# A change to a kernel

A Trainium2 kernel in raw Bass. Each change is traced through the code before it is run; then its result is given, and at the end why.

## The inputs

From the reference program:

~~~python
D_MODEL = 1024
BATCH = 1
SEQ = 1024
DEPTH = 2
N_MIXERS = 2
N_SWA_LAYERS = (DEPTH + 1) // 2
N_DIFF_LAYERS = DEPTH // 2
HEAD_DIM = 64
QBLK = 128
SWA_HEADS = D_MODEL // HEAD_DIM
SWA_KV_HEADS = SWA_HEADS // 4
SWA_GROUP = SWA_HEADS // SWA_KV_HEADS
WINDOW = 128
KBLK = QBLK + 2 * WINDOW
SWA_QKV_WIDTH = (SWA_HEADS + 2 * SWA_KV_HEADS) * HEAD_DIM
DIFF_HEADS = D_MODEL // (2 * HEAD_DIM)
DIFF_VDIM = 2 * HEAD_DIM
DIFF_QKV_WIDTH = 2 * DIFF_HEADS * HEAD_DIM * 2 + DIFF_HEADS * DIFF_VDIM
N_GROUPS = 4
EXPERTS_PER_GROUP = 8
N_EXPERTS = N_GROUPS * EXPERTS_PER_GROUP
TOP_K = 2
D_EXPERT = D_MODEL // 2
MOE_BLK = 128
NORM_EPS = 1e-6
SUBLN_EPS = 1e-5
kernel_name = "hybrid_swa_diffattn_hmoe_encoder"
_drawn_inputs = setup_inputs
def setup_inputs(seed: int = 0) -> dict:
    key = jax.random.key(seed)
    ks = jax.random.split(key, 20)
    f32 = jnp.float32
    nrm = lambda k, shape, scale: jax.random.normal(k, shape, f32) * scale
    return {
        "x": jax.random.normal(ks[0], (BATCH, SEQ, D_MODEL), f32),
        "norm_mix": 1.0 + nrm(ks[1], (DEPTH, D_MODEL), 0.02),
        "norm_ffn": 1.0 + nrm(ks[2], (DEPTH, D_MODEL), 0.02),
        "swa_w_qkv": nrm(ks[3], (N_SWA_LAYERS, D_MODEL, SWA_QKV_WIDTH), D_MODEL ** -0.5),
        "swa_w_o": nrm(ks[4], (N_SWA_LAYERS, SWA_HEADS * HEAD_DIM, D_MODEL), (SWA_HEADS * HEAD_DIM) ** -0.5),
        "swa_sink": nrm(ks[5], (N_SWA_LAYERS, SWA_HEADS), 0.5),
        "diff_w_qkv": nrm(ks[6], (N_DIFF_LAYERS, D_MODEL, DIFF_QKV_WIDTH), D_MODEL ** -0.5),
        "diff_w_o": nrm(ks[7], (N_DIFF_LAYERS, DIFF_HEADS * DIFF_VDIM, D_MODEL), (DIFF_HEADS * DIFF_VDIM) ** -0.5),
        "diff_lambda": nrm(ks[8], (N_DIFF_LAYERS, 4, HEAD_DIM), 0.1),
        "diff_subln": 1.0 + nrm(ks[9], (N_DIFF_LAYERS, DIFF_VDIM), 0.02),
        "moe_w_group": nrm(ks[10], (DEPTH, D_MODEL, N_GROUPS), D_MODEL ** -0.5),
        "moe_b_group": nrm(ks[11], (DEPTH, N_GROUPS), 0.01),
        "moe_w_router": nrm(ks[12], (DEPTH, D_MODEL, N_EXPERTS), D_MODEL ** -0.5),
        "moe_b_router": nrm(ks[13], (DEPTH, N_EXPERTS), 0.01),
        "moe_w_gate": nrm(ks[14], (DEPTH, N_EXPERTS, D_MODEL, D_EXPERT), D_MODEL ** -0.5),
        "moe_w_up": nrm(ks[15], (DEPTH, N_EXPERTS, D_MODEL, D_EXPERT), D_MODEL ** -0.5),
        "moe_w_down": nrm(ks[16], (DEPTH, N_EXPERTS, D_EXPERT, D_MODEL), D_EXPERT ** -0.5),
        "final_norm": 1.0 + nrm(ks[17], (D_MODEL,), 0.02),
    }
def setup_inputs(seed=0):
    import zlib
    import numpy as np
    out = dict(_drawn_inputs(seed))
    spreads = {}
    factors = {}
    for name, (base, spread) in spreads.items():
        noise = np.random.default_rng([zlib.crc32(name.encode()), seed]).standard_normal(out[name].shape)
        drawn = base * np.exp(spread * noise) if base else spread * noise
        out[name] = jnp.asarray(drawn.astype(out[name].dtype))
    for name, factor in factors.items():
        out[name] = (out[name] * factor).astype(out[name].dtype)
    return out
~~~

## The kernel

This version passes the check below. Parts that the changes do not touch are left out, as marked.

~~~python
import math
from contextlib import ExitStack
import concourse.bass as bass
from concourse import mybir
F32 = mybir.dt.float32
F32R = mybir.dt.float32r
I32 = mybir.dt.int32
ALU = mybir.AluOpType
ACT = mybir.ActivationFunctionType
AX = mybir.AxisListType.X
P = 128
T = 1024
D = 1024
NT = T // P
KD = D // P
HALF = 512
HEAD = 64
Q_SCALE = HEAD ** -0.5
NORM_EPS = 1e-6
SUBLN_EPS = 1e-5
MASKED = -1e30
HALVES = (slice(0, 64), slice(64, 128))
GROUPS = 4
PER_GROUP = 8
EXPERTS = GROUPS * PER_GROUP
HIDDEN = 512
KH = HIDDEN // P
TOP_K = 2
CAP = 96
SPARE = T * TOP_K // CAP
ROWS = EXPERTS + SPARE
COLS = ROWS + 2
STEPS = T // CAP
PIECE = KD * HIDDEN // 2
EARLY = 4
class Step:
    def __init__(self, eng, sem, base=0):
        self.eng, self.sem, self.base, self.n = eng, sem, base, 0
    def __call__(self, instruction):
        self.n += 1
        instruction.then_inc(self.sem, 1)
        self.eng.wait_ge(self.sem, self.base + self.n)
def wait_count(eng, sem, count):
    if not (isinstance(count, int) and count == 0):
        eng.wait_ge(sem, count)
def wait_apart(eng, sem, count, passed):
    eng.wait_ge(sem, count)
    eng.sem_inc(passed, 1)
class Trunk:
    def __init__(self, nc, stack):
        self.nc, self.stack, self.used = nc, stack, []
    def sem(self, name):
        handle = self.nc.alloc_semaphore(name=name)
        self.used.append(handle)
        return handle
    def lasting_sem(self, name):
        return self.nc.alloc_semaphore(name=name)
    def clear_semaphores(self):
        numbers = sorted(h.num for h in self.used)
        spans = []
        for n in numbers:
            if spans and spans[-1][1] == n:
# ... lines 63 to 69 stand in the diff
                    pool.sem_clear(range(a, b))
        for h in self.used:
            self.nc.release_semaphore(h)
        self.used = []
def setup(t):
    nc = t.nc
    keep = t.stack.enter_context
    t.x = keep(nc.sbuf_tensor("x_res", [P, NT, D], F32))
    t.ident = keep(nc.sbuf_tensor("ident", [P, P], F32))
    t.zero_col = keep(nc.sbuf_tensor("zero_col", [P, 1], F32))
    t.eps_col = keep(nc.sbuf_tensor("eps_col", [P, 1], F32))
    t.weight = keep(nc.sbuf_tensor("choice_weight", [P, 2, NT], F32))
    t.router = Router(t, keep)
    t.out_slot = keep(nc.sbuf_tensor("choice_slot", [P, 2 * NT], I32))
    t.shared = keep(nc.sbuf_tensor("shared", [P, 3 * 4 * 3 * P], F32))
    t.first_back = [t.shared[:, i * D:(i + 1) * D] for i in range(EARLY)]
    t.first_gathered = [t.lasting_sem(f"first_back_{i}") for i in range(EARLY)]
    t.first_count = [0] * EARLY
    made = t.sem("const_made")
    with nc.Block() as block:
        @block.gpsimd
        def _(pool):
            pool.memset(t.ident[:, :], 0.0).then_inc(made, 1)
            pool.memset(t.zero_col[:, :], 0.0)
            pool.memset(t.eps_col[:, :], NORM_EPS)
            pool.wait_ge(made, 1)
            pool.affine_select(out=t.ident[:, :], in_=t.ident[:, :], compare_op=ALU.not_equal, fill=1.0,
                               base=0, pattern=[[-1, P]], channel_multiplier=1).then_inc(made, 1)
class Router:
    def __init__(self, t, keep):
        sb = lambda what, *shape: keep(t.nc.sbuf_tensor(f"router_{what}", [P, *shape], F32))
        self.w, self.b, self.gain = sb("w", KD, GROUPS + EXPERTS), sb("b", GROUPS + EXPERTS), sb("gain", KD)
        self.loaded = t.lasting_sem("router_loaded")
    def load(self, sp, args, i):
        cut = GROUPS
        by_block = lambda a: a.rearrange("(k p) n -> p k n", p=P)
        sp.dma_start(self.w[:, :, 0:cut], by_block(args["moe_w_group"][i])).then_inc(self.loaded, 16)
        sp.dma_start(self.w[:, :, cut:], by_block(args["moe_w_router"][i])).then_inc(self.loaded, 16)
        sp.dma_start(self.b[:, 0:cut], args["moe_b_group"][i].unsqueeze(0).broadcast_to((P, GROUPS))).then_inc(self.loaded, 16)
        sp.dma_start(self.b[:, cut:], args["moe_b_router"][i].unsqueeze(0).broadcast_to((P, EXPERTS))).then_inc(self.loaded, 16)
        sp.dma_start(self.gain[:, :], args["norm_ffn"][i].rearrange("(k p) -> p k", p=P),
                     allow_slow_non_contiguous=True).then_inc(self.loaded, 16)
class Resident:
    def complete(self, eng, tt):
        pass
    def add(self, dve, tt):
        pass
class Loaded(Resident):
    def __init__(self, t, x_rows):
        self.t, self.x_rows = t, x_rows
        self.loaded = [t.sem(f"x_loaded_{i}") for i in range(NT // 2)]
    def load(self, sp):
        for i, loaded in enumerate(self.loaded):
            sp.dma_start(self.t.x[:, 2 * i:2 * i + 2, :], self.x_rows[2 * i * P:2 * (i + 1) * P, :]
                         .rearrange("(a p) n -> p a n", p=P)).then_inc(loaded, 16)
    def complete(self, eng, tt):
        eng.wait_ge(self.loaded[tt // 2], 16)
def gather_back(t, pool, m, into, landed):
    tt, c = divmod(m, 2)
    pool.indirect_dma_start(out=into, out_offset=None, in_=t.dram[1],
                            in_offset=bass.IndirectOffsetOnAxis(t.out_slot[:, c * NT + tt:c * NT + tt + 1], 0)).then_inc(landed, 16)
class Combined:
    def __init__(self, t, name, more=()):
        self.t, self.buffers = t, t.first_back + list(more)
        self.gathered = t.first_gathered + [t.sem(f"{name}_back_{i}") for i in range(len(more))]
        self.base = list(t.first_count) + [0] * len(more)
        for i in range(EARLY):
            t.first_count[i] += 2 * NT // len(self.buffers)
        self.added = t.sem(f"{name}_added")
    def gather(self, pool):
        bufs = len(self.buffers)
        for m in range(EARLY, 2 * NT):
            if m >= bufs:
                pool.wait_ge(self.added, m - bufs + 1)
            gather_back(self.t, pool, m, self.buffers[m % bufs], self.gathered[m % bufs])
    def add(self, dve, tt):
        bufs = len(self.buffers)
        for c in range(TOP_K):
            m = 2 * tt + c
# ... lines 149 to 176 left out
        at = tt % self.tiles_T
# ... lines 178 to 274 left out
        at = 0
# ... lines 276 to 366 left out
def windowed_attention(t, gain, w_qkv, w_o, sink, x_rows, args):
# ... lines 368 to 374 left out
    before = [sum(tiles[:i]) for i in range(NT)]
    TILES = sum(tiles)
    with ExitStack() as ctx:
# ... lines 378 to 409 left out
        v_turned, v_rows_ready = t.sem("a0_v_turned"), t.sem("a0_v_rows_ready")
# ... lines 411 to 416 left out
        with nc.Block() as block:
            @block.sync
# ... lines 419 to 431 left out
            @block.gpsimd
# ... lines 433 to 438 left out
            @block.scalar
# ... lines 440 to 491 left out
            @block.vector
            def _(dve):
# ... lines 494 to 514 left out
                def group(g, last_group):
                    own = Step(dve, dve_own, OWN * g)
                    own(dve.tensor_copy(sink4[:, :], sinks[:, bass.ds(g * QH, QH)]))
                    def value_rows(b):
# ... lines 519 to 522 left out
                        last.then_inc(v_rows_ready, 1)
# ... lines 524 to 598 left out
            @block.tensor
            def _(pe):
                def group(g, first_group):
# ... lines 602 to 607 left out
                    def head_scores(i):
                        n = 8 * g + i
                        a, b = blocks[i]
                        if i == 0:
                            pe.wait_ge(parts_ready, 6 * g + 4)
                        if i == 3:
                            pe.wait_ge(parts_ready, 6 * g + 6)
                        for h in range(QH):
                            if i >= 1:
                                pe.wait_ge(biased, 4 * (n - 1) + h + 1)
                            for k_part in (k_hi, k_lo):
                                last = pe.matmul(S[:, h, 0:tiles[i] * P], q_parts[:, h, i * P:(i + 1) * P],
                                                 k_part[:, a * P:(b + 1) * P], start=(k_part is k_hi), stop=(k_part is k_lo))
                            last.then_inc(scores, 1)
# ... lines 622 to 647 left out
                    for o in range(6):
# ... lines 649 to 652 left out
                        if o == 4:
                            head_scores(0)
                            value_rows(0)
                    head_scores(1)
                    value_rows(1)
                    for i in range(NT):
                        if i + 2 < NT:
                            head_scores(i + 2)
                        if i == 0:
                            pe.wait_ge(v_rows_ready, 2 * g + 2)
                        product(i)
                group(0, True)
                with pe.Fori(1, KV) as g:
                    group(g, False)
                for tt in range(NT):
                    out_proj.tensor(pe, tt)
def route(t, name, gain, layer, moe):
    nc = t.nc
    NL = GROUPS + EXPERTS
    PAD = EXPERTS // 2
    PARTS = ((0, NT // 2), (NT // 2, NT))
    with ExitStack() as ctx:
        sb = lambda *a: ctx.enter_context(nc.sbuf_tensor(*a))
        ps = lambda *a: ctx.enter_context(nc.psum_tensor(*a))
        turn_banks = ps(f"{name}_T", [P, 4, HALF], F32)
        L_ps = ps(f"{name}_L", [P, 2, HALF], F32)
        turned = lambda tt: turn_banks[:, 2 * (tt % 2):2 * (tt % 2) + 2, :].rearrange("p b (k n) -> p (b k) n", k=4)
        R_ps = ps(f"{name}_R", [P, HALF], F32)
        C_ps = ps(f"{name}_C", [P, HALF], F32)
        table_ps, owner_ps = L_ps[0:CAP, 0, 0:2 * COLS], L_ps[0:1, 1, 0:P]
        BUFS, router = 4, t.router
        gain_b = sb(f"{name}_gain", [P, D], F32)
        junk = sb(f"{name}_junk", [P, D], F32)
        hn = sb(f"{name}_rows", [P, BUFS, D], F32)
        xT = sb(f"{name}_xT", [P, 2, KD, P], F32)
        ssq, rms, rstd = (sb(f"{name}_{what}", [P, NT], F32) for what in ("ssq", "rms", "rstd"))
        w_sb = sb(f"{name}_w", [P, KD, NL], F32)
        lT = moe.xg[0:NL, 0:T]
        lg = sb(f"{name}_lg", [P, NT, NL], F32)
        below = sb(f"{name}_below", [P, P], F32)
        ones = sb(f"{name}_ones", [P, P], F32)
        below_r, ones_r = sb(f"{name}_below_r", [P, P], F32R), sb(f"{name}_ones_r", [P, P], F32R)
        count_i = sb(f"{name}_count_i", [P, CAP], I32)
        count_up = sb(f"{name}_count_up", [P, CAP], F32)
        count_dn = sb(f"{name}_count_dn", [P, CAP], F32)
        at_i, tile_i = sb(f"{name}_at_i", [P, 1], I32), sb(f"{name}_tile_i", [P, 2, NT], I32)
        at = sb(f"{name}_at", [P, 1], F32)
        tile = sb(f"{name}_tile", [P, 2 * NT], F32)
        in_lo = lambda a, n: moe.lo[1][:, a:a + 2 * NT * n].rearrange("p (c n) -> p c n", n=n)
        place_hot, token_hot = in_lo(0, CAP), in_lo(2 * NT * CAP, 2 * COLS)
        row_hot = junk[:, 0:2 * NT * COLS].rearrange("p (c n) -> p c n", n=COLS)
        listed = sb(f"{name}_listed", [CAP, COLS], F32)
        v = lambda what, *shape: sb(f"{name}_{what}", [P, *shape], F32)
        gm, gh, gs = v("gm", NT), v("gh", NT, GROUPS), v("gs", NT, GROUPS)
        gd, gsum, pg = v("gd", NT, GROUPS), v("gsum", NT), v("pg", NT)
        le = v("le", NT, EXPERTS)
        top = v("top", 2, NT)
        seen = v("seen", NT, EXPERTS)
        code = v("code", 2, NT)
        hot = v("hot", 2, NT * EXPERTS)
        hots = sb(f"{name}_hots", [P, NT + 1, EXPERTS], F32R)
        diff, ex, den = v("diff", NT), v("ex", NT), v("den", NT)
        pick = v("pick", 2, NT * EXPERTS)
        place, extra0, more = v("place", 2 * NT), v("extra0", 2 * NT), v("more", 2 * NT)
        over = v("over", EXPERTS * STEPS)
        runs, first = v("runs", 2, PAD + EXPERTS), v("first", EXPERTS)
        stepped = v("stepped", 2 * NT * STEPS)
        expert, row, slot_of_row = (v(what, 2 * NT) for what in ("expert", "row", "slot_of_row"))
        owner_cmp, owner = v("owner_cmp", EXPERTS), v("owner", 1)
        steps_of = v("steps_of", STEPS)
        s = lambda what: t.sem(f"{name}_{what}")
        made, fixed = s("made"), s("fixed")
        gain_loaded, squared, rms_ready, inverted, rows_ready = (s(n) for n in
                                                                 ("gain_loaded", "squared", "rms", "inverted", "rows_ready"))
        x_turned, xT_ready, logits_done, lT_ready, lg_done = (s(n) for n in
                                                              ("x_turned", "xT_ready", "logits_done", "lT_ready", "lg_done"))
        w_scaled = s("w_scaled")
        rows_stored = [s(f"rows_stored_{i}") for i in range(BUFS)]
        own_s, act_in, act_out = s("own"), s("act_in"), s("act_out")
# ... lines 732 to 738 stand in the diff
                for piece in range(2):
                    moe.load(sp, 0, piece, 0)
                for tt in range(NT):
                    sp.wait_ge(rows_ready, tt + 1)
                    sp.dma_start(moe.hn_rows[tt * P:(tt + 1) * P, :], hn[:, tt % BUFS, :]).then_inc(rows_stored[tt % BUFS], 16)
                for w in range(1, 3):
                    for piece in range(2):
                        moe.load(sp, w, piece, 0)
                for stored in rows_stored:
                    sp.wait_ge(stored, 16 * NT // BUFS)
            @block.gpsimd
            def _(pool):
                pool.memset(ones[:, :], 1.0).then_inc(made, 1)
                pool.iota(count_i[:, :], pattern=[[1, CAP]], base=0, channel_multiplier=0).then_inc(made, 1)
                pool.iota(at_i[:, :], pattern=[[0, 1]], base=0, channel_multiplier=1).then_inc(made, 1)
                pool.iota(tile_i[:, :, :], pattern=[[0, 2], [1, NT]], base=0, channel_multiplier=0).then_inc(made, 1)
                pool.wait_ge(made, 1)
                pool.affine_select(out=below[:, :], in_=ones[:, :], compare_op=ALU.is_gt, fill=0.0, base=0,
                                   pattern=[[1, P]], channel_multiplier=-1).then_inc(made, 1)
                for stored in rows_stored:
                    pool.wait_ge(stored, 16 * NT // BUFS)
                pool.wait_ge(table_ready, 1)
                moe.gather(pool, moe.table[:, 0:1])
            @block.scalar
            def _(act):
                def logits_out(part):
                    a, b = PARTS[part]
                    act.wait_ge(logits_done, b)
                    act.copy(lT[:, a * P:b * P], L_ps[0:NL, part, :]).then_inc(lT_ready, 1)
                for tt in range(NT):
                    if tt:
                        act.wait_ge(squared, tt)
                    act.activation(junk[:, :], t.x[:, tt, :], ACT.Square, bias=t.zero_col[:, :],
                                   accum_out=ssq[:, tt:tt + 1]).then_inc(squared, 1)
                    if tt == PARTS[1][0] + 1:
                        logits_out(0)
                    act.wait_ge(x_turned, tt + 1)
                    if tt >= 2:
                        act.wait_ge(logits_done, tt - 1)
                    act.copy(xT[:, tt % 2, :, :], turned(tt)).then_inc(xT_ready, 1)
                    act.wait_ge(squared, tt + 1)
                    act.activation(rms[:, tt:tt + 1], ssq[:, tt:tt + 1], ACT.Sqrt, bias=t.eps_col[:, :],
                                   scale=1.0 / D).then_inc(rms_ready, 1)
                logits_out(1)
                act.wait_ge(act_in, 2)
                act.activation(gd[:, :, :], gd[:, :, :], ACT.Exp, bias=t.zero_col[:, :]).then_inc(act_out, 1)
                act.wait_ge(act_in, 3)
                act.activation(ex[:, :], diff[:, :], ACT.Exp, bias=t.zero_col[:, :]).then_inc(act_out, 1)
                for w in range(2):
                    for piece in range(2):
                        act.wait_ge(moe.raw_loaded[w][piece], 16)
                        moe.high_part(act, w, piece)
            @block.tensor
            def _(pe):
                def turn(tt):
                    if tt >= 2:
                        pe.wait_ge(xT_ready, tt - 1)
                    for k in range(KD):
                        last = pe.transpose(turn_banks[:, 2 * (tt % 2) + k // 4, k % 4 * P:(k % 4 + 1) * P],
                                            t.x[:, tt, k * P:(k + 1) * P], t.ident[:, :])
                    last.then_inc(x_turned, 1)
                def logits(tt):
                    part, at = divmod(tt, NT // 2)
                    pe.wait_ge(xT_ready, tt + 1)
                    for k in range(KD):
                        last = pe.matmul(L_ps[0:NL, part, at * P:(at + 1) * P], w_sb[:, k, :], xT[:, tt % 2, k, :],
                                         start=(k == 0), stop=(k == KD - 1))
                    last.then_inc(logits_done, 1)
                def by_token(part):
                    pe.wait_ge(lT_ready, part + 1)
                    if part:
                        pe.wait_ge(act_in, part)
                    for tt in range(*PARTS[part]):
                        last = pe.transpose(R_ps[:, tt * NL:(tt + 1) * NL], lT[:, tt * P:(tt + 1) * P], t.ident[0:NL, 0:NL])
                    last.then_inc(lg_done, 1)
                def counts(part):
                    a, b = PARTS[part]
                    pe.wait_ge(hot_ready, part + 1)
                    last = NT + 1 if part == 0 else b
# ... lines 818 to 844 left out
            @block.vector
# ... lines 846 to 977 left out
def differential_attention(t, gain, w_qkv, w_o, lam, subln, lambda_init, x_rows, args):
# ... lines 979 to 983 left out
    with ExitStack() as ctx:
# ... lines 985 to 1016 left out
        vT_ready, v_turned, v_rows_ready = (t.sem(f"a1_{n}") for n in ("vT_ready", "v_turned", "v_rows_ready"))
# ... lines 1018 to 1023 left out
        with nc.Block() as block:
            @block.sync
# ... lines 1026 to 1037 left out
            @block.gpsimd
# ... lines 1039 to 1044 left out
            @block.scalar
            def _(act):
# ... lines 1047 to 1049 left out
                def head(h, last_head):
# ... lines 1051 to 1064 left out
                    for o in range(6):
# ... lines 1066 to 1077 left out
                        else:
                            act.copy(vT[:, cols], out).then_inc(vT_ready, 1)
                            act.wait_ge(v_turned, 2 * h + n + 1)
                            act.copy(v_rows[:, 4 * n:4 * n + 4, :], TB[:, n, :].rearrange("p (a b) -> p a b", b=VD))\
                               .then_inc(v_rows_ready, 1)
# ... lines 1083 to 1115 left out
            @block.vector
# ... lines 1117 to 1176 left out
                                                                scalar=Q_SCALE, in1=q_parts[part, c, cols].bitcast(F32),
                                                                op0=ALU.mult, op1=ALU.subtract)
                            elif j == 1:
                                for there in HALVES:
                                    last = dve.tensor_tensor(k_lo[there, c, cols], out[part],
                                                             k_hi[part, c, cols].bitcast(F32), ALU.subtract)
                        if j < 2:
                            last.then_inc(parts_ready, 1)
                        if n == 1 and j < 2 and not last_head:
                            projections.low_part(dve, h + 1, j)
                        if o == 4:
                            biased_scores(0)
                            mix(0)
                    for i in range(NT):
                        if i + 1 < NT:
                            biased_scores(i + 1)
                        if i >= 2:
                            head_out(i - 2)
                        if i > 0:
                            mix(i)
                        if i == 4 and not last_head:
                            projections.low_part(dve, h + 1, 2)
                    head_out(NT - 2)
                    head_out(NT - 1)
                    own(dve.tensor_scalar(bias[:, :], bias[:, :], 2.0 ** (-8.0 / HEADS), None, ALU.mult))
                    assert own.n == OWN
                with dve.Fori(0, HEADS - 1) as h:
                    head(h, False)
                head(HEADS - 1, True)
                own = Step(dve, prep, prepared)
                dve.wait_ge(rms_out, 1)
                own(dve.reciprocal(o_rstd[:, :, :], o_rms[:, :, :]))
                def scale(tt):
                    dve.tensor_tensor(o_rows[:, tt, :, :], o_rows[:, tt, :, :],
                                      o_rstd[:, tt, :].unsqueeze(2).broadcast_to((P, HEADS, VD)), ALU.mult).then_inc(scaled, 1)
                def o_part(tt):
                    for b in range(2):
                        dve.wait_ge(out_proj.o_hi_done, 2 * tt + b + 1)
                        part = slice(b * HALF, (b + 1) * HALF)
                        dve.scalar_tensor_tensor(out=out_proj.o_lo[:, tt % 2, part], in0=TB[:, b, :], scalar=sub_g[:, :],
                                                 in1=out_proj.o_hi[:, tt % 2, part].bitcast(F32),
                                                 op0=ALU.mult, op1=ALU.subtract).then_inc(out_proj.o_lo_done, 1)
                scale(0)
                scale(1)
                o_part(0)
                for tt in range(NT):
                    if tt + 2 < NT:
                        scale(tt + 2)
                    if tt + 1 < NT:
                        o_part(tt + 1)
                    out_proj.vector(dve, tt)
            @block.tensor
            def _(pe):
                def head(h, first_head):
                    def value_rows(b):
                        pe.wait_ge(vT_ready, 2 * h + b + 1)
                        for a in range(4):
                            last = pe.transpose(TB[:, b, a * P:(a + 1) * P], vT[:, (4 * b + a) * P:(4 * b + a + 1) * P],
                                                t.ident[:, :])
                        last.then_inc(v_turned, 1)
                    def head_scores(i):
                        n = NT * h + i
                        for c in range(2):
                            if i >= 1:
                                pe.wait_ge(biased, 2 * (n - 1) + c + 1)
                            for b in range(2):
                                for k_part in (k_hi, k_lo):
                                    last = pe.matmul(S[:, 2 * c + b, :], q_parts[:, c, i * P:(i + 1) * P],
                                                     k_part[:, c, b * HALF:(b + 1) * HALF],
                                                     start=(k_part is k_hi), stop=(k_part is k_lo))
                            last.then_inc(scores, 1)
                    def product(i):
                        n = NT * h + i
                        pe.wait_ge(mixed_ready, n + 1)
                        for b in range(2):
                            if i >= 1:
                                pe.wait_ge(mixT_ready, 2 * (n - 1) + b + 1)
                            for a in range(4):
                                k = 4 * b + a
# ... lines 1256 to 1261 stand in the diff
                            if k % 4 == 0:
                                pe.wait_ge(mixT_ready, 2 * n + k // 4 + 1)
                            last = pe.matmul(O[:, i % 2, 0:VD], mixT[:, i % 2, k * P:(k + 1) * P], v_rows[:, k, :],
                                             start=(k == 0), stop=(k == KD - 1))
                        last.then_inc(pv_done, 1)
                    for o in range(6):
                        (j, n), out = projections.order[o], projected(o)
                        if o == 4:
                            pe.wait_ge(parts_ready, 4 * h + 1)
                        projections.tensor(pe, out, h, o, first_head)
                        if o == 4:
                            pe.wait_ge(parts_ready, 4 * h + 4)
                            head_scores(0)
# ... lines 1275 to 1285 stand in the diff
                    head(h, False)
                def turn_o(tt):
                    pe.wait_ge(scaled, tt + 1)
                    for b in range(2):
                        if tt >= 1:
                            pe.wait_ge(out_proj.o_lo_done, 2 * (tt - 1) + b + 1)
                        for a in range(4):
                            last = pe.transpose(TB[:, b, a * P:(a + 1) * P], o_rows[:, tt, 4 * b + a, :], t.ident[:, :])
                        last.then_inc(o_turned, 1)
                turn_o(0)
                for tt in range(NT):
                    if tt + 1 < NT:
                        turn_o(tt + 1)
                    out_proj.tensor(pe, tt)
def final_norm(t, gain, out):
    nc = t.nc
    BUFS = 8
    with ExitStack() as ctx:
        sb = lambda *a: ctx.enter_context(nc.sbuf_tensor(*a))
        back = sb("f_back", [P, BUFS - EARLY, D], F32)
        source = Combined(t, "f", [back[:, i, :] for i in range(BUFS - EARLY)])
        gain_b, junk = sb("f_gain", [P, D], F32), sb("f_junk", [P, D], F32)
        rows = sb("f_rows", [P, NT, D], F32)
        ssq, rms, rstd = sb("f_ssq", [P, NT], F32), sb("f_rms", [P, NT], F32), sb("f_rstd", [P, NT], F32)
        gain_loaded, squared, rms_ready, chain, ready, stored = (
            t.sem(f"f_{n}") for n in ("gain_loaded", "squared", "rms_ready", "chain", "ready", "stored"))
        with nc.Block() as block:
            @block.sync
            def _(sp):
                sp.dma_start(gain_b[:, :], gain.broadcast_to((P, D))).then_inc(gain_loaded, 16)
                for tt in range(NT):
                    sp.wait_ge(ready, tt + 1)
                    sp.dma_start(out[0, tt * P:(tt + 1) * P, :], rows[:, tt, :]).then_inc(stored, 16)
                sp.wait_ge(stored, 16 * NT)
            @block.gpsimd
            def _(pool):
                source.gather(pool)
            @block.scalar
            def _(act):
                for tt in range(NT):
                    source.complete(act, tt)
                    if tt:
                        act.wait_ge(squared, tt)
                    act.activation(junk[:, :], t.x[:, tt, :], ACT.Square, bias=t.zero_col[:, :],
                                   accum_out=ssq[:, tt:tt + 1]).then_inc(squared, 1)
                    act.wait_ge(squared, tt + 1)
                    act.activation(rms[:, tt:tt + 1], ssq[:, tt:tt + 1], ACT.Sqrt, bias=t.eps_col[:, :],
                                   scale=1.0 / D).then_inc(rms_ready, 1)
            @block.vector
            def _(dve):
                source.add(dve, 0)
                for tt in range(NT):
                    if tt + 1 < NT:
                        source.add(dve, tt + 1)
                    dve.wait_ge(rms_ready, tt + 1)
                    dve.reciprocal(rstd[:, tt:tt + 1], rms[:, tt:tt + 1]).then_inc(chain, 1)
                    if tt == 0:
                        dve.wait_ge(gain_loaded, 16)
                    dve.wait_ge(chain, tt + 1)
                    dve.scalar_tensor_tensor(out=rows[:, tt, :], in0=t.x[:, tt, :], scalar=rstd[:, tt:tt + 1],
                                             in1=gain_b[:, :], op0=ALU.mult, op1=ALU.mult).then_inc(ready, 1)
class Experts:
    def __init__(self, t, name, w_gate, w_up, w_down, dram, ctx):
        nc = t.nc
        sb = lambda *a: ctx.enter_context(nc.sbuf_tensor(*a))
        self.t, self.name = t, name
        self.weights = (w_gate, w_up, w_down)
        self.hn_rows, self.out_rows = dram
        self.raw = [sb(f"{name}_raw_gate", [P, KD * HIDDEN], F32), t.shared[:, 0:KD * HIDDEN],
                    sb(f"{name}_raw_down", [P, KD * HIDDEN], F32)]
        self.table = sb(f"{name}_table", [CAP, COLS], I32)
        self.control = sb(f"{name}_control", [1, COLS + 1], I32)
        self.xg = sb(f"{name}_xg", [CAP, D], F32)
        s = lambda what: t.sem(f"{name}_{what}")
        self.gathered = t.lasting_sem(f"{name}_gathered")
        names = ("gate", "up", "down")
        self.raw_loaded = [[s(f"{w}_loaded_{piece}") for piece in range(2)] for w in names]
        self.hi_done, self.lo_done = ([s(f"{w}_{n}") for w in names] for n in ("hi_done", "lo_done"))
        self.hi, self.lo = ([sb(f"{name}_{n}_{w}", [P, KD * HIDDEN], F32R) for w in names[:2]] for n in ("hi", "lo"))
    def load(self, sp, w, piece, expert, to=None):
        to = w if to is None else to
        k = KH if w == 2 else KD
        cut = slice(piece * PIECE, (piece + 1) * PIECE)
        rows = self.weights[w][expert].rearrange("(p k) n -> p (k n)", k=k) if isinstance(expert, int) else \
            self.weights[w][bass.ds(expert, 1)].rearrange("e (p k) n -> p (e k n)", k=k)
        sp.dma_start(self.raw[to][:, cut], rows[:, cut]).then_inc(self.raw_loaded[to][piece], 16)
    def high_part(self, act, w, piece):
        cut = slice(piece * PIECE, (piece + 1) * PIECE)
        act.copy(self.hi[w][:, cut], self.raw[w][:, cut]).then_inc(self.hi_done[w], 1)
    def low_part(self, eng, w, b, piece):
        eng.wait_ge(self.hi_done[w], 2 * b + piece + 1)
        cut = slice(piece * PIECE, (piece + 1) * PIECE)
        eng.tensor_tensor(self.lo[w][:, cut], self.raw[w][:, cut], self.hi[w][:, cut].bitcast(F32), ALU.subtract)\
           .then_inc(self.lo_done[w], 1)
    def gather(self, pool, rows):
        pool.indirect_dma_start(out=self.xg[:, :], out_offset=None, in_=self.hn_rows,
                                in_offset=bass.IndirectOffsetOnAxis(rows, 0)).then_inc(self.gathered, 16)
    def run(self):
        t, nc, name = self.t, self.t.nc, self.name
        with ExitStack() as ctx:
            sb = lambda *a: ctx.enter_context(nc.sbuf_tensor(*a))
            ps = lambda *a: ctx.enter_context(nc.psum_tensor(*a))
            self.hi.append(sb(f"{name}_hi_down", [P, KH * D], F32R))
            self.lo.append(sb(f"{name}_lo_down", [P, KH * D], F32R))
            hi, lo, lo_done = self.hi, self.lo, self.lo_done
            pick, xg, gathered = sb(f"{name}_pick", [CAP, 1], I32), self.xg, self.gathered
            x_hi, x_lo = sb(f"{name}_x_hi", [P, KD * CAP], F32R), sb(f"{name}_x_lo", [P, KD * CAP], F32R)
            gated = sb(f"{name}_gated", [CAP, HIDDEN], F32)
            hid = sb(f"{name}_hid", [CAP, HIDDEN], F32)
            h_hi, h_lo = sb(f"{name}_h_hi", [P, KH * CAP], F32R), sb(f"{name}_h_lo", [P, KH * CAP], F32R)
            y = sb(f"{name}_y", [CAP, D], F32)
            G, U, HT = ps(f"{name}_G", [P, HALF], F32), ps(f"{name}_U", [P, HALF], F32), ps(f"{name}_HT", [P, HALF], F32)
            Y, XT = ps(f"{name}_Y", [P, 2, HALF], F32), ps(f"{name}_XT", [P, 2, HALF], F32)
            s = lambda what: t.sem(f"{name}_{what}")
            gate_done, up_done, down_done = s("gate_done"), s("up_done"), s("down_done")
# ... lines 1401 to 1407 stand in the diff
                last = steady_blocks(eng) + 2
                step(0, True, False)
                step(1, False, False)
                with eng.Fori(2, last) as b:
# ... lines 1412 to 1418 stand in the diff
                        sp.wait_ge(lo_done[w], 2 * b + piece - 1)
                        self.load(sp, w, piece, expert)
                    def expert_of(b):
                        return sp.value_load(self.control[0:1, bass.ds(b + 1, 1)], min_val=0, max_val=EXPERTS - 1)
                    last = steady_blocks(sp) + 2
                    for w in range(3):
                        for piece in range(2):
                            load(w, piece, 1, 1)
                    second = expert_of(2)
                    for w in range(2):
                        for piece in range(2):
                            load(w, piece, 2, second)
                    with sp.Fori(2, last) as b:
                        following, expert = expert_of(b + 1), expert_of(b)
                        for w in range(2):
                            for piece in range(2):
                                load(w, piece, b + 1, following)
                        for piece in range(2):
                            load(2, piece, b, expert)
                    expert = expert_of(last)
                    for piece in range(2):
                        sp.wait_ge(lo_done[0], 2 * last + 1 + piece)
                        self.load(sp, 2, piece, expert, 0)
                @block.gpsimd
                def _(pool):
                    def gather(b):
                        pool.wait_ge(gathered, 16 * b)
                        pool.tensor_copy(pick[:, :], self.table[:, b:b + 1] if isinstance(b, int) else self.table[:, bass.ds(b, 1)])\
                            .then_inc(picked, 1)
                        pool.wait_ge(x_turned, b)
                        wait_apart(pool, picked, b, pick_seen)
                        self.gather(pool, pick[:, :])
                    def store(b):
                        pool.wait_ge(y_copied, b + 1)
                        rows = self.out_rows.rearrange("(r c) n -> r c n", c=CAP)
                        pool.dma_start(rows[b] if isinstance(b, int) else rows[bass.ds(b, 1)].rearrange("r c n -> (r c) n"),
                                       y[:, :]).then_inc(y_stored, 16)
                    last = steady_blocks(pool) + 2
                    for b in range(1, 4):
                        gather(b)
                    store(0)
                    with pool.Fori(2, last - 1) as b:
                        gather(b + 2)
                        store(b - 1)
                    for b in (last - 2, last - 1, last):
                        store(b)
                    wait_apart(pool, y_stored, 16 * (last + 1), pick_seen)
                    for m in range(EARLY):
                        gather_back(t, pool, m, t.first_back[m], t.first_gathered[m])
                def times(pe, out, left, right, K, N, piece):
                    (l_hi, l_lo), (r_hi, r_lo) = left, right
                    for k in range(piece * K // 2, (piece + 1) * K // 2):
                        rows = slice(k * CAP, (k + 1) * CAP)
                        for n in range(N // HALF):
                            cols = slice(k * N + n * HALF, k * N + (n + 1) * HALF)
                            pe.matmul(out[n], l_hi[:, rows], r_hi[:, cols], start=(k == 0), stop=False)
                            pe.matmul(out[n], l_lo[:, rows], r_hi[:, cols], start=False, stop=False)
                            last = pe.matmul(out[n], l_hi[:, rows], r_lo[:, cols], start=False, stop=(k == K - 1))
                    return last
                @block.tensor
                def _(pe):
                    def turn_x(b):
                        pe.wait_ge(gathered, 16 * (b + 1))
                        wait_count(pe, x_lo_done, 2 * b)
                        for half in range(2):
                            for k in range(4):
                                kk = 4 * half + k
                                last = pe.transpose(XT[:, half, k * CAP:(k + 1) * CAP], xg[:, kk * P:(kk + 1) * P],
                                                    t.ident[0:CAP, 0:CAP])
                        last.then_inc(x_turned, 1)
                    def turn_h(b):
                        pe.wait_ge(hid_done, b + 1)
                        wait_count(pe, h_lo_done, b)
                        for k in range(KH):
                            last = pe.transpose(HT[:, k * CAP:(k + 1) * CAP], hid[:, k * P:(k + 1) * P],
                                                t.ident[0:CAP, 0:CAP])
                        last.then_inc(h_turned, 1)
                    def down(b, last=False):
                        w = 0 if last else 2
                        pe.wait_ge(h_lo_done, b + 1)
                        wait_count(pe, y_copied, b)
# ... lines 1500 to 1524 left out
                @block.scalar
                def _(act):
# ... lines 1527 to 1538 left out
                    def y_part(b):
                        act.wait_ge(down_done, 2 * b + 2)
                        wait_count(act, y_stored, 16 * b)
                        act.copy(y[:, :].rearrange("q (n m) -> q n m", n=2), Y[0:CAP, :, :]).then_inc(y_copied, 1)
# ... lines 1543 to 1566 left out
                @block.vector
# ... lines 1568 to 1611 left out
def program(nc, args, out, stages=99):
    with ExitStack() as stack:
# ... lines 1614 to 1631 left out
        with nc.Block() as block:
            @block.sync
# ... lines 1634 to 1654 left out
~~~

## The check

Each version is built for the chip and then run in the instruction-level simulator with its race detector on. The run must end, and the outputs must be finite and agree with the reference within bounds. A version can fail by a data race, a semaphore race, a deadlock, NaN or inf, wrong values, a read of memory that it has not written, or a refusal by the build. The simulator fills memory that was never written with NaN and refuses most reads of bytes that still belong to an earlier tile.

## Change 1, to the kernel above

~~~diff
--- before.py
+++ after.py
@@ -63,7 +63,7 @@
                 spans[-1][1] = n + 1
             else:
                 spans.append([n, n + 1])
-        with self.nc.Block() as block:
+        with self.nc.Block(no_gpsimd_drain=True) as block:
             @block.gpsimd
             def _(pool):
                 for a, b in spans:
@@ -732,7 +732,7 @@
         owners_counted, owners_turned = s("owners_counted"), s("owners_turned")
         hot_ready, counted, slots_hot, tabled = s("hot_ready"), s("counted"), s("slots_hot"), s("tabled")
         table_ready = s("table_ready")
-        with nc.Block() as block:
+        with nc.Block(no_gpsimd_drain=True) as block:
             @block.sync
             def _(sp):
                 sp.dma_start(gain_b[:, :], gain.broadcast_to((P, D))).then_inc(gain_loaded, 16)
@@ -1256,6 +1256,8 @@
                                 last = pe.transpose(TB[:, b, a * P:(a + 1) * P], mixed[:, i % 2, k * P:(k + 1) * P],
                                                     t.ident[:, :])
                             last.then_inc(m_turned, 1)
+                        if i + 3 < NT:
+                            head_scores(i + 3)
                         if i >= 2:
                             pe.wait_ge(o_ready, n - 1)
                         for k in range(KD):
@@ -1275,11 +1277,9 @@
                             value_rows(0)
                     head_scores(1)
                     value_rows(1)
+                    head_scores(2)
+                    pe.wait_ge(v_rows_ready, 2 * h + 2)
                     for i in range(NT):
-                        if i + 2 < NT:
-                            head_scores(i + 2)
-                        if i == 0:
-                            pe.wait_ge(v_rows_ready, 2 * h + 2)
                         product(i)
                 head(0, True)
                 with pe.Fori(1, HEADS) as h:
@@ -1401,7 +1401,7 @@
             picked, x_turned, x_hi_done, x_lo_done = s("picked"), s("x_turned"), s("x_hi"), s("x_lo")
             gated_done, hid_done, h_turned, h_hi_done, h_lo_done = s("gated"), s("hid"), s("h_turned"), s("h_hi"), s("h_lo")
             pick_seen = s("pick_seen")
-            y_copied, y_stored = s("y_copied"), s("y_stored")
+            y_copied, y_stored = s("y_copied"), t.lasting_sem(f"{name}_y_stored")
             def steady_blocks(eng):
                 return eng.value_load(self.control[0:1, 0:1], min_val=EXPERTS - 3, max_val=ROWS - 3)
             def in_turn(eng, step):
@@ -1412,7 +1412,7 @@
                     step(b, False, False)
                 step(last, False, True)
                 return last
-            with nc.Block() as block:
+            with nc.Block(no_gpsimd_drain=True) as block:
                 @block.sync
                 def _(sp):
                     def load(w, piece, b, expert):
~~~

### Trace

1. The hunks, in order.
- `clear_semaphores`: the block gets `no_gpsimd_drain=True`. It holds only the Pool `sem_clear` calls over `t.used`.
- `route`: the same flag. Touches Pool's `memset`, `iota`, `affine_select`, and `moe.gather` into `xg` with `gathered`.
- Differential `product(i)`: `head_scores(i + 3)` is added after the `m_turned` transposes. Touches `S`, `biased`, `scores`, `TB`, `O`.
- Differential `head`: `head_scores(2)` and the `v_rows_ready` wait leave the loop; `head_scores(i + 2)` is removed.
- `y_stored` becomes a `lasting_sem`, so it leaves `t.used`.
- `Experts.run`: the same flag. Touches the stores to `out_rows`, the gathers into `xg`, and the four `gather_back` DMAs into `first_back`.

2. PE order, head h = 0. Old: scores 0, 1, 2, wait `v_rows_ready >= 2`, product 0, scores 3, product 1, and so on. New: scores 0, 1, 2, the same wait, then in product i the transposes, scores i+3, the PV matmuls. The prefix up to product 0's transposes is identical. Scores 3 used to follow PV(0) and now precedes it. Coverage: `i + 3 < NT` gives i = 0..4, so scores 3..7; with 0, 1, 2 that is eight calls, and `scores` still rises 16 per head, in ascending order.

3. Does `S` stay ordered? `head_scores(i)` waits `biased >= 2 * (n - 1) + c + 1` before overwriting `S[:, 2 * c + b, :]`. For i = 3, h = 0: 5 and 6. For i = 7: 13 and 14. For h = 1, i = 3, n = 11: 21 and 22. The wait travels with the call, so the overwrite still follows DVE's read of the previous scores.

4. Can the earlier wait deadlock? DVE's order is B0, mix0, B1, B2, mix1, B3, head_out0, mix2, B4, head_out1, mix3, where Bj is `biased_scores(j)`. Scores i+3 needs B(i+2), issued on DVE's trip i+1.
- i = 0: B2. Ahead of it are B0, mix0, B1; no `head_out`.
- i = 1: B3, first on trip 2, before `head_out(0)`.
- i = 2: B4 on trip 3, behind `head_out(0)` and `mix(2)`. PV(0) was issued before product 2.
- i = 4: B6 on trip 5, behind `head_out(2)`, `mix(4)` and `low_part(dve, h + 1, 2)`. PV(3) is already issued.
In general the last `head_out` ahead of B(i+2) is `head_out(i - 2)`, which needs at most PV(i-2), while PE stalls only ahead of PV(i). `mix(i)` ahead of it has already been met, since `pe.wait_ge(mixed_ready, n + 1)` opens product i. On DVE's printed order no cycle passes through PV(i).

5. The ACT side. B(i+2) may wait on ACT having consumed an earlier score buffer. A cycle needs ACT to wait on `pv_done` for i before that work. The ACT loop body and `biased_scores` are left out. The old order bounds the exposure: scores i+3 was issued just after PV(i) and is now just before, so only a dependence of B(i+2) on PV(i) itself would be new. `mixT[:, i % 2]` is double-buffered, so its reuse depends on PV(i-2) or PV(i-1), both issued earlier.

6. Neighbours on PE. The moved matmuls sit between transposes into `TB` and PV into `O`. Each score group opens with `start=(k_part is k_hi)` in its own slice `S[:, 2 * c + b, :]` of 512 fp32, a full bank. No accumulation group is open at that point: PV(i) starts afterwards with `start=(k == 0)`. The Trainium skill, "PSUM — Partial Sum Buffer", states that matmuls start and complete in program order and that a first matmul clears bits only in its own bank, so `O` is untouched. PV keeps `pe.wait_ge(o_ready, n - 1)` and `mixT_ready >= 2 * n + k // 4 + 1`. The `v_rows_ready >= 2 * h + 2` wait still precedes every PV. The next head's overwrite of `q_parts` and `k_hi` now sees the last scores earlier, not later.

7. `route` without the Pool drain. `made` counts five increments; the `affine_select` writes `below`, which feeds `below_r` in left-out DVE lines, ahead of `table_ready`, which Pool itself waits for. The one Pool item still in flight at block end is the gather. It increments `gathered`, a lasting semaphore, and the next users of `xg` wait: `turn_x(0)` has `pe.wait_ge(gathered, 16 * (b + 1))`, 16, and `gather(1)` has `pool.wait_ge(gathered, 16 * b)`, also 16. It reads `hn_rows` and `table`, both outside `route`'s scope. The earlier use of `xg` as `lT` ends before `table_ready`. Both the reader of `xg`, `turn_x(0)`, and its next writer, `gather(1)`, are covered by those waits.

8. `run` without the drain: semaphores fed from Pool's queue. `picked` is passed by `wait_apart(pool, picked, b, pick_seen)`. `y_stored`: stores run for b = 0, then b-1 over `Fori(2, last - 1)`, i.e. 1..last-3, then last-2, last-1, last. That is last+1 stores, matching `wait_apart(pool, y_stored, 16 * (last + 1), pick_seen)`. With last = 31: 32 stores, 512. ACT waits `16 * b`; store b needs `y_copied >= b + 1`, which follows ACT's wait on `16 * b`, so only one store is in flight per count. As a lasting semaphore it is never cleared, so no clear meets a DMA increment. It is named per layer and allocated per `run`; `lasting_sem` is the same `alloc_semaphore` call and `t.used` loses the entry. One extra semaphore, layer 0's, is held past `clear_semaphores`. `pick_seen` is raised by `sem_inc` in Pool's own stream, the stream that later clears it.

9. The four `gather_back` DMAs now cross the block end. They read `t.dram[1]` after the `y_stored` wait and `t.out_slot`, and write `t.shared[:, i * D:(i + 1) * D]`, columns 0..4095, each on its own lasting `first_gathered[m]`. The Trainium skill, "DMA: Bandwidth & Descriptors", states that only the full completion count shows the data has landed. `Combined` carries `gathered` and `base` for that purpose; the waiting lines of `add` are left out. Other users of `t.shared`: `raw[1]` is loaded in the next `route`, after the attention block has consumed the buffers. Any use of `t.shared` inside differential attention is in left-out lines. `out_rows` and `out_slot` are rewritten only in the next layer's MoE, after `add` has passed all sixteen gathers.

10. `clear_semaphores` without the drain. The block issues no DMA. In flight across it are only DMAs on `first_gathered`, which is not in the cleared spans. Whether the clears are ordered before the next block's first increments depends on what the flag removes from the block-end barrier; the Trainium skill does not say, and the builder's lines are left out.

11. Weighing. The PE reorder keeps every wait and count (steps 2 to 6). Every Pool DMA that can outlive a block increments an uncleared semaphore with a waiting reader (steps 7 to 9). No printed line gives a certain fault. The possible ones, in rank: a clear unordered with the next block's semaphore use (step 10), then a `t.shared` access beside `gather_back`, then a cycle through ACT. The riskiest new access shown is the route gather into `xg` crossing the block end, closed by `pe.wait_ge(gathered, 16 * (b + 1))`. The forecast is a pass, with a semaphore race as the main alternative.

Verdict before the run: it passes the check (chance of passing: 62 in 100).

### Result

The version passed the check. It also gave the right result on a Trainium2 chip.

## Why change 1 passed

A near version failed with a semaphore race:

~~~text
SemaphoreRace: Pool (I-7735) drains, which waits for semaphore $206  to reach 512, the software DGE's count for the DMAs it queued on it, but the semaphore is at 0 after being decremented or cleared by Pool (I-4810) without a dma_reset: on hardware Pool is still waiting (dma_reset the semaphore before clearing it).
~~~

From that version to this one:

~~~diff
--- before.py
+++ after.py
@@ -1402,5 +1402,5 @@
             gated_done, hid_done, h_turned, h_hi_done, h_lo_done = s("gated"), s("hid"), s("h_turned"), s("h_hi"), s("h_lo")
             pick_seen = s("pick_seen")
-            y_copied, y_stored = s("y_copied"), s("y_stored")
+            y_copied, y_stored = s("y_copied"), t.lasting_sem(f"{name}_y_stored")
             def steady_blocks(eng):
                 return eng.value_load(self.control[0:1, 0:1], min_val=EXPERTS - 3, max_val=ROWS - 3)
~~~

The place most open to failure is the pairing of `no_gpsimd_drain=True` on `Experts.run` with `clear_semaphores`. Pool's `store(b)` queues `last + 1` DMAs, each `.then_inc(y_stored, 16)`; the message's 512 equals 32 stores.

The rule comes from the message: the next Pool drain waits for a semaphore to reach the software DGE's count for the DMAs Pool queued on it, so after such DMAs the semaphore must not be cleared without a `dma_reset` before that next drain.

In the near version `y_stored` came from `s("y_stored")`, joined `t.used` and was zeroed by `pool.sem_clear(range(a, b))`, likely I-4810. With the block's own drain gone, a later drain (I-7735) found 0 instead of 512. The message leaves $206 unnamed; the count and the one-line diff point to `y_stored`. `wait_apart(pool, y_stored, 16 * (last + 1), pick_seen)` stands in both versions and did not prevent the failure. In the kernel before the change, the same clearable semaphore was likely protected by the block-end drain coming before the clear.

`t.lasting_sem(f"{name}_y_stored")` keeps it out of `t.used`, so the count survives. The other printed Pool DMAs in the undrained blocks use `gathered` and `first_gathered`, also lasting. The near version on a chip is not run; the message says Pool would still be waiting there.

The trace in hindsight. Step 8 found the deciding line but gave a true reason that is not the deciding one: "no clear meets a DMA increment". All stores had landed before the clear; the hazard is a later drain finding the count zeroed. Steps 10 and 11 feared a clear unordered with the next block and ranked the `xg` gather riskiest, missing that rule.

Step 4 holds: trip 3 issues B4 first, after `head_out(0)` and `mix(2)` of trip 2, and `head_out(0)` needs only PV(0), which PE has already issued; the counts there and in steps 2, 3 and 8 recount correctly.

Steps 5, 7, 9 and 10 rested on left-out lines; the passing check and chip run showed none of those doubts.

To carry over. When `no_gpsimd_drain=True` is added to a block, list every semaphore that Pool-issued DMAs increment there and check that none is cleared before the next Pool drain; an explicit wait for the full count does not replace that check.
